# A change to a kernel

A Trainium2 kernel in raw Bass. Each change is traced through the code before it is run; then its result is given, and at the end why.

## The inputs

From the reference program:

~~~python
D_MODEL = 1024
BATCH = 1
SEQ = 256
DEPTH = 1
HG_HEADS = 4
HG_DK = 128
HG_DV = 128
HG_KEY_WIDTH = HG_HEADS * HG_DK
HG_WIDTH = HG_HEADS * HG_DV
HG_CHUNK = 64
MB_HEADS = 8
MB_DH = 64
MB_WIDTH = MB_HEADS * MB_DH
MB_BLOCK = 256
MB_TOPK = 3
MB_QCHUNK = 16
REL_BUCKETS = 32
REL_MAX_DIST = 128
N_GROUPS = 4
EXPERTS_PER_GROUP = 8
N_EXPERTS = N_GROUPS * EXPERTS_PER_GROUP
TOP_K = 2
EXPERT_HIDDEN = 512
MOE_BLOCK = 128
DN_ALPHA = (2.0 * DEPTH) ** 0.25
DN_BETA = (8.0 * DEPTH) ** -0.25
NORM_EPS = 1e-5
IN_SIZES = (HG_KEY_WIDTH, HG_KEY_WIDTH, HG_WIDTH, HG_WIDTH, MB_WIDTH, MB_WIDTH, MB_WIDTH, D_MODEL, D_MODEL)
IN_COLS = sum(IN_SIZES)
DEPTH_2 = 2
FOX_HEADS = 8
FOX_HEAD_DIM = 64
DIFF_HEADS = 4
DIFF_HEAD_DIM = 64
DIFF_V_DIM = 2 * DIFF_HEAD_DIM
FOX_WIDTH = FOX_HEADS * FOX_HEAD_DIM
DIFF_WIDTH = DIFF_HEADS * DIFF_V_DIM
MIX_WIDTH = FOX_WIDTH + DIFF_WIDTH
D_FF = 2816
Q_BLOCK = 128
ROPE_THETA = 10000.0
FFN_RES_WEIGHT = 0.5
IN_COLS_2 = int(sum(IN_SPLITS))
def setup_inputs(seed=0):
    out = dict(first_inputs(seed))
    for name, value in second_inputs(seed + 1).items():
        if name != "x":
            out[name + "_2"] = value
    return out
def setup_inputs(seed=0):
    import zlib
    import numpy as np
    out = dict(_drawn_inputs(seed))
    spreads = {}
    factors = {'lb_logits': 3.875,
     'hg_norm_g': 2.798,
     'rel_bias': 3.114,
     'b_group': 4.058,
     'b_expert': 4.35,
     'ffn1_norm_2': 4.287,
     'lambda_q1_2': 4.528,
     'diff_subln_2': 17.005,
     'ffn2_norm_2': 5.815,
     'final_norm_2': 7.493,
     'mix_norm_2': 2.973,
     'lambda_q2_2': 3.714,
     'lambda_k2_2': 3.305}
    for name, (base, spread) in spreads.items():
        noise = np.random.default_rng([zlib.crc32(name.encode()), seed]).standard_normal(out[name].shape)
        drawn = base * np.exp(spread * noise) if base else spread * noise
        out[name] = __import__('jax').numpy.asarray(drawn.astype(out[name].dtype))
    for name, factor in factors.items():
        out[name] = (out[name] * factor).astype(out[name].dtype)
    return out
~~~

## The kernel

This version passes the check below. Parts that the changes do not touch are left out, as marked.

~~~python
import math
from contextlib import ExitStack
import numpy as np
import concourse.bass as bass
from concourse import mybir
F32 = mybir.dt.float32
F32R = mybir.dt.float32r
I32 = mybir.dt.int32
ALU = mybir.AluOpType
ACT = mybir.ActivationFunctionType
AX = mybir.AxisListType
P = 128
T = 256
TT = T // P
D = 1024
KB = D // P
# ... lines 17 to 20 left out
DH = 64
BUCKETS = 32
MAX_DIST = 128
GROUPS = 4
PER_GROUP = 8
EXPERTS = GROUPS * PER_GROUP
ROUTED = GROUPS + EXPERTS
# ... lines 28 to 47 left out
WIN = 32
# ... lines 49 to 65 left out
SEEN = (slice(0, P), slice(P, 3 * P))
CONSTS = {"ident": P, "ones": P, "tri": P, "tri_strict": P, "band": SUB * SUB,
# ... lines 68 to 73 left out
ROWS = {"b_router": ROUTED}
# ... lines 75 to 80 left out
PAIRS = KB // 2
# ... lines 82 to 102 left out
LAYER_FULL = [n + (ROUNDS if i < EXPERT_SLOTS else 0) for i, n in enumerate(FIRST_FULL)]
FIRST_SPLIT = FIRST_SLOTS - 1
FIRST_H = KB + PAIRS + 2 + KB
class Chain:
# ... lines 107 to 112 left out
    def mark(self, instruction):
        instruction.then_inc(self.sem, 1)
        self.n += 1
    def wait(self):
        self.eng.wait_ge(self.sem, self.n)
# ... lines 118 to 122 left out
def program(nc, x_in, first_w, moe_w, layer_w, consts_in, late_in, iota_in, params_in, rows_in, b_v_in, out):
    ctx = ExitStack()
    with ctx:
        def sb(name, shape, dt=F32):
            return ctx.enter_context(nc.sbuf_tensor(name, shape, dt))
# ... lines 128 to 137 left out
        def S(name):
            if name not in sems:
                sems[name] = ctx.enter_context(nc.semaphore(name))
            return sems[name]
# ... lines 142 to 151 left out
        x_t = sb("x_t", [P, KB, T])
        h_t = sb("h_t", [P, KB, T])
        sq = sb("sq", [P, KB, T])
# ... lines 155 to 194 left out
        band_p = h_t[:, :, :].rearrange("p (r h) t -> p r h t", r=2)
        attended = sq[:, 4:8, :]
        band_rows = stat[:, 0, :]
        hg_scores = h_t[:, 0:6, :].rearrange("p n t -> p (n t)").rearrange("p (h n t) -> p h n t", h=4, n=3)
        wide = h_t[:, :, :].rearrange("p n (d t) -> p n d t", d=SUB)
# ... lines 200 to 203 left out
        after_sums = sq[:, :, :].rearrange("p k t -> p (k t)")
        share, picked_t, y = (after_sums[:, i * T:(i + 1) * T].rearrange("p (s n) -> p s n", s=2) for i in range(3))
        share_t = after_sums[:, 3 * T:4 * T]
        two = {n: after_sums[:, 4 * T + i * P:4 * T + (i + 1) * P] for i, n in enumerate(("sg", "hid", "hid_t"))}
        pick = after_sums[:, 6 * T:6 * T + TT * WIN].rearrange("p (j n) -> p j n", j=TT)
        router_g = probs_t[:, :, :, :].rearrange("p u j t -> p (u j t)")[:, 0:KB * ROUTED]\
# ... lines 210 to 215 left out
        partner = h_t
# ... lines 217 to 221 left out
        ps = [ctx.enter_context(nc.psum_tensor(f"bank{i}", [P, 512], F32)) for i in range(8)]
# ... lines 223 to 261 left out
        def row(name, i, n):
            at = r_at[name][0] + i
            return rows[0:1, at:at + n]
# ... lines 265 to 316 left out
        ones, ident = const("ones"), const("ident")
        seen = probs[:, :, :, :].rearrange("p u j t -> p u (j t)")[:, :, 0:3 * P]
        seen_t = probs_t[:, :, :, :].rearrange("p u j t -> p u (j t)")[:, :, 0:3 * P]
        block = ctx.enter_context(nc.Block())
        @block.sync
        def _(sp):
# ... lines 323 to 326 left out
            sp.dma_start(x_t[:], x_in).then_inc(S("x_loaded"), 16)
# ... lines 328 to 346 left out
            sp.wait_ge(S("logits_done"), 2)
            fill(3, moe_w[3])
            sp.wait_ge(S("meta_ready"), 1)
# ... lines 350 to 380 left out
            for p in range(PAIRS):
                pair = slice(2 * p, 2 * p + 2)
                sp.wait_ge(S("h_made"), 2 * p + 2)
                sp.dma_start(out[:, pair, :], h_t[:, pair, :]).then_inc(S("stored"), 16)
            sp.wait_ge(S("stored"), 16 * PAIRS)
        @block.gpsimd
        def _(pool):
            own = Chain(pool, S("pool_own"))
            pool.memset(h_t[:], 0.0).then_inc(S("band_p_zero"), 1)
# ... lines 390 to 407 left out
            def normalised(layer, n):
                pool.wait_ge(S("pair_recip_ready"), 8 * layer + n + 1)
                first = 2 * (n % 2)
                for unit in (first, first + 1):
# ... lines 412 to 414 left out
                    if n < 4 and unit == first:
                        own.mark(m)
# ... lines 417 to 421 left out
            def squares_folded(value):
                for i in range(2):
                    pool.wait_ge(S("sq_ready"), PAIRS * (1 + value) + 2 * i + 2)
                    a, b = sq[:, 4 * i:4 * i + 2, :], sq[:, 4 * i + 2:4 * i + 4, :]
                    pool.tensor_tensor(a, a, b, ALU.add).then_inc(S("sq_folded"), 1)
            def front_folded(n):
                pool.wait_ge(S("x_updates"), PAIRS * (n - 1) + 2)
                pool.tensor_tensor(h_t[:, 0:2, :], x_t[:, 0:2, :], x_t[:, 2:4, :], ALU.add)\
# ... lines 430 to 432 left out
                    n = CHUNKS * (2 * layer + f) + c
                    pool.wait_ge(S("silu_done"), n + 1)
                    sg = gated[:, n % 2, :]
                    pool.tensor_tensor(sg, sg, stat[:, 3, :], ALU.mult).then_inc(S("silu_scaled"), 1)
            attention()
            pool.wait_ge(S("x_updates"), 2)
            own(pool.tensor_tensor(h_t[:, 0:2, :], x_t[:, 0:2, :], x_t[:, 2:4, :], ALU.add))
            pool.wait_ge(S("x_updates"), 3)
            own(pool.tensor_tensor(h_t[:, 0:2, :], h_t[:, 0:2, :], x_t[:, 4:6, :], ALU.add))
            pool.tensor_tensor(h_t[:, 0, :], h_t[:, 0, :], h_t[:, 1, :], ALU.add).then_inc(S("x_by_pool"), 1)
            pool.wait_ge(S("wide_done"), PAIRS)
            pool.dma_start(iota, iota_in).then_inc(S("iota_loaded"), 16)
            pool.wait_ge(S("sum_ready"), 2)
# ... lines 446 to 452 stand in the diff
                own.mark(pool.tensor_tensor(x_t[:, pair, :], h_t[:, pair, :], by, ALU.mult))
            own.wait()
            for k in range(KB):
                m = pool.tensor_scalar(x_t[:, k, :], x_t[:, k, :], param("ln1_b", k), None, ALU.add)
            m.then_inc(S("x_by_pool"), 1)
            front_folded(2)
            pool.wait_ge(S("x_updates"), 2 * PAIRS)
            pool.dma_start(three["late"], late_in).then_inc(S("late_loaded"), 16)
            for layer in range(LAYERS):
                squares_folded(3 * layer + 1)
                scaled(layer, 0)
                squares_folded(3 * layer + 2)
                for n in range(PAIRED):
# ... lines 466 to 468 left out
        @block.tensor
        def _(pe):
            def half(bank, i, parts=P):
                return ps[bank][0:parts, i * T:(i + 1) * T]
# ... lines 473 to 478 left out
            def second_norm_sums():
                keep_clock(7)
                pe.wait_ge(S("folded"), 3)
                for b in range(2):
                    last = pe.matmul(half(0, 0), ones, h_t[:, b, :], start=b == 0, stop=b == 1)
                last.then_inc(S("sum_ready"), 1)
                keep_clock(9)
                for i, k in enumerate((0, 1, 4, 5)):
                    if i % 2 == 0:
                        pe.wait_ge(S("folded"), 4 + i // 2)
                    for j in range(TT):
                        last = pe.matmul(ps[1][:, j:j + 1], sq[:, k, j * P:(j + 1) * P], ones[:, 0:1],
                                         start=i == j == 0, stop=k == 5, skip_group_check=True)
                last.then_inc(S("sum_ready"), 1)
                spread_factor(1, 2)
            def keep_clock(n, bank=3):
                for _ in range(n):
                    pe.matmul(half(bank, 0), ident, consts[:, 0:T], start=True, stop=True)
# ... lines 497 to 500 left out
            def score(n):
# ... lines 502 to 505 left out
                for j in range(TT):
                    for unit in range(2):
                        rows_of = slice(DH * unit, DH * (unit + 1))
                        last = pe.matmul(ps[2 + unit][:, SEEN[j]], mq[rows_of, n, j * P:(j + 1) * P],
                                         mk[rows_of, n, 0:(j + 1) * P], start=True, stop=True)
                last.then_inc(S("score_done"), 1)
            def turn(n):
# ... lines 513 to 515 left out
                for unit in range(2):
                    for i in range(3):
                        last = pe.transpose(ps[6 + unit][:, i * P:(i + 1) * P],
                                            seen[:, 2 * (n % 2) + unit, i * P:(i + 1) * P], ident)
                last.then_inc(S("turned"), 1)
            def values(n):
# ... lines 522 to 527 left out
                for i in range(TT):
                    for unit in range(2):
                        at = 512 + (2 * n + unit) * DH
                        last = pe.matmul(ps[5][DH * unit:DH * (unit + 1), i * P:T], vtok[:, i, at:at + DH],
                                         seen_t[:, unit, i * T:(i + 1) * T - i * P], start=i == 0, stop=i == TT - 1,
                                         skip_group_check=True)
                last.then_inc(S("o_ready"), 1)
            pe.wait_ge(S("x_loaded"), 16)
            def diagonal(d):
                pe.wait_ge(S("band_p_ready"), d + 1)
                for h in range(HG_HEADS):
                    last = pe.matmul(ps[4][WIN * h:WIN * (h + 1), 0:T], const("one_row")[:, WIN - 1 - d:2 * WIN - 1 - d],
                                     band_p[:, d % 2, h, :], start=d == 0, stop=d == SUB - 1)
                last.then_inc(S("band_done"), 1)
            def turn_band():
                pe.wait_ge(S("band_rows_ready"), 1)
                for j in range(TT):
                    last = pe.transpose(ps[4][:, j * P:(j + 1) * P], band_rows[:, j * P:(j + 1) * P], ident)
                last.then_inc(S("band_turned"), 1)
            def level(m):
# ... lines 548 to 553 left out
                for h in range(HG_HEADS):
                    if m == 3:
                        last = pe.matmul(ps[7][:, h * P:(h + 1) * P], k_hg[:, h, 0:P], q_hg[:, h, P:T],
                                         start=True, stop=True)
                    for j in range(TT if m < 3 else 0):
                        late_t = q_hg[:, h, j * P:(j + 1) * P].rearrange("p (c two l) -> p c two l", two=2, l=n)[:, :, 1, :]
                        at = (2 * h + j) * (P // 2)
                        last = pe.matmul(ps[(2, 3, 6)[m]][:, at:at + P // 2].rearrange("p (c l) -> p c l", l=n),
                                         k_hg[:, h, j * P:(j + 1) * P], late_t, start=True, stop=True)
                last.then_inc(S("level_done"), 1)
            def hg_out():
# ... lines 565 to 567 left out
                for h in range(HG_HEADS):
                    bank = 4 + h // 2
                    pe.matmul(half(bank, h % 2), vtok[:, 0, h * P:(h + 1) * P], hg_scores[:, h, 0:2, :],
                              start=True, stop=False, skip_group_check=True)
                    last = pe.matmul(ps[bank][:, h % 2 * T + P:(h % 2 + 1) * T], vtok[:, 1, h * P:(h + 1) * P],
                                     hg_scores[:, h, 2, :], start=False, stop=True, skip_group_check=True)
                last.then_inc(S("hg_o_ready"), 1)
            def hg_sums():
                pe.wait_ge(S("hg_sq_ready"), 1)
                for n in range(HG_HEADS * TT):
                    last = pe.matmul(ps[3][:, n:n + 1], sq[:, n // 2, n % 2 * P:(n % 2 + 1) * P], ones[:, 0:1],
                                     start=True, stop=True)
                last.then_inc(S("hg_sum_ready"), 1)
            def hg_factors():
                pe.wait_ge(S("factor_ready"), 1)
                for n in range(HG_HEADS * TT):
                    last = pe.matmul(ps[6 + n // 4][:, n % 4 * P:(n % 4 + 1) * P],
                                     diff_stat[:, n:n + 1].to_broadcast([P, P]), ident, start=True, stop=True)
                last.then_inc(S("factor_spread"), 1)
# ... lines 587 to 626 left out
            def column_block(u, side, i, out_ap):
# ... lines 628 to 632 left out
                for k in range(KB):
                    cols = slice((at + k) * P, (at + k + 1) * P)
                    if n == 0:
                        m = pe.matmul(out_ap, first_raw(0)[:, cols], x_t[:, k, :], start=k == 0, stop=k == KB - 1)
# ... lines 637 to 645 left out
            def value_block(u, i):
                n, v = V_FIRST + i, V_ORDER[i]
                pe.wait_ge(S("lo_a_ready"), n)
                for j in range(TT):
                    tokens = slice(j * P, (j + 1) * P)
                    pe.matmul(half(unit_bank(u), j), ones[0:1, :], b_v[:, v * VCOLS:(v + 1) * VCOLS],
                              start=True, stop=False)
                    for k in range(KB):
                        cols = slice(k * VCOLS, (k + 1) * VCOLS)
                        m = product(half(unit_bank(u), j), wide_hi(k)[:, tokens], wide_lo(k)[:, tokens],
# ... lines 656 to 661 left out
            for u, (what, i) in enumerate(units):
                if u == 1:
                    pe.wait_ge(S("h_ready"), KB)
                if u == 2:
                    pe.wait_ge(S("params_loaded"), 16)
                    pe.wait_ge(S("tables_loaded"), 3 * 16)
                    pe.matmul(half(5, 0, 8), param("rel", 0, 8, BUCKETS), const("bucket", BUCKETS),
# ... lines 669 to 674 left out
                else:
                    for side in range(2):
                        column_block(u, side, i + side, half(unit_bank(u), side))
            def ab_side(j, side):
                n = AB_AT + j // 3
                for k in range(4):
                    at = (j % 3 * KB + side * 4 + k) * P
                    m = product(half(j % 4, side), first_hi(n)[:, at:at + P], first_lo(n)[:, at:at + P],
# ... lines 683 to 699 left out
            def out_block(j, k):
                i = OUT_AT + j * KB
                n, at = AB_AT + i // PER_SLOT, (i % PER_SLOT + k) * P
                return product(half(4 + j // 2, j % 2), first_hi(n)[:, at:at + P], first_lo(n)[:, at:at + P],
                               wide_hi(k), wide_lo(k), k == 0 and j % 2 == 0, k == KB - 1, skip_group_check=True)
# ... lines 705 to 709 left out
                out_block(1, k)
            pe.wait_ge(S("h_ready"), FIRST_H)
            out_block(0, KB - 1).then_inc(S("slot_used"), 1)
            out_block(1, KB - 1).then_inc(S("wide_done"), 1)
            for j in range(2, KB):
                if j == 4:
                    pe.wait_ge(S("lo_a_ready"), AB_AT + 4)
                elif j == 7:
                    pe.wait_ge(S("lo_a_ready"), AB_AT + 5)
                for k in range(KB):
                    last = out_block(j, k)
                if j % 2:
                    last.then_inc(S("wide_done"), 1)
# ... lines 723 to 741 stand in the diff
                    for j in range(TT):
# ... lines 743 to 758 stand in the diff
            for j in range(TT):
                for k in range(KB):
# ... lines 761 to 767 stand in the diff
            pe.matmul(ps[3][:, 0:EXPERTS], strict, assigned[:, 0, :], start=True, stop=True)
            pe.matmul(ps[3][:, EXPERTS:2 * EXPERTS], ones, assigned[:, 0, :], start=True, stop=False)
            pe.matmul(ps[3][:, EXPERTS:2 * EXPERTS], strict, assigned[:, 1, :], start=False, stop=True)
            pe.matmul(ps[3][0:EXPERTS, P:2 * P], assigned[:, 0, :], ones, start=True, stop=False)
            pe.matmul(ps[3][0:EXPERTS, P:2 * P], assigned[:, 1, :], ones, start=False, stop=True)\
                .then_inc(S("counts_done"), 1)
            keep_clock(1, 0)
            pe.wait_ge(S("counts_ready"), 1)
            few = strict[0:EXPERTS, 0:EXPERTS]
            pe.matmul(ps[2][:, 160:160 + EXPERTS], counts_t[:, P:2 * P], ident[0:EXPERTS, 0:EXPERTS],
                      start=True, stop=True)
            pe.matmul(ps[2][:, 192:192 + EXPERTS], counts_t[:, P:2 * P], few, start=True, stop=True)\
                .then_inc(S("starts_done"), 1)
            x_tok = vtok
            def combine(start, told=None):
                for side in range(2):
                    for g in range(GROUP):
                        rows_of = slice(WIN * g, WIN * (g + 1))
                        m = pe.matmul(half(4 + g, side), y[rows_of, side, :], share_t[rows_of, :],
                                      start=start and side == 0, stop=True, skip_group_check=True)
                        if told and side:
                            m.then_inc(S(told), 1)
            def expert_weights(n0, at, turn):
                m = n0 + at // SLOT
                if at % SLOT < D:
                    pe.wait_ge(moe_full[m], moe_fills(m) + 16 + 16 * turn)
                    settled(pe)
                return moe_slot(m)[:, at % SLOT:at % SLOT + D]
# ... lines 796 to 801 stand in the diff
                                       max_val=16 * (EXPERTS + ASSIGNED // WIN) + WINDOWS)
                before, passes = packed // 16, packed % 16
                n0 = EXPERT_SLOTS * held
                with pe.Fori(0, passes) as w:
                    pe.wait_ge(S("select_ready"), before + w + 1)
                    settled(pe)
                    for j in range(TT):
                        for g in range(GROUP):
                            m = pe.matmul(ps[2][WIN * g:WIN * (g + 1), 0:T], pick[:, j, :],
                                          x_tok[:, j, T * g:T * (g + 1)], start=j == 0, stop=j == TT - 1)
                    m.then_inc(S("picked_done"), 1)
                    pe.wait_ge(S("picked_ready"), before + w + 1)
                    settled(pe)
# ... lines 815 to 859 left out
            keep_clock(4)
            def norm_sum(value):
                pe.wait_ge(S("sq_summed"), value)
                pe.matmul(half(4, 0), ones, sq[:, 0, :], start=True, stop=True).then_inc(S("sum_ready"), 1)
# ... lines 864 to 868 left out
            def swiglu(layer, f):
# ... lines 870 to 872 left out
                def gate_up(c):
# ... lines 874 to 878 left out
                    for side, k in sorted(order, key=lambda n: n[1]) if c == 0 else order:
# ... lines 880 to 883 left out
                        m = weight_product(half(bank, side), q, (side * KB + k) * P, h_hi[:, k, :], h_lo[:, k, :],
                                           start=side == k == 0, stop=k == KB - 1, skip_group_check=True)
                    m.then_inc(S("a_used"), 1)
                def down(c):
# ... lines 888 to 890 left out
                    for j in range(KB):
                        m = weight_product(half(4 + j // 2, j % 2), q, (2 * KB + j) * P, hid_hi[:, n % 3, :],
                                           hid_lo[:, n % 3, :], start=c == 0 and j % 2 == 0, stop=c == CHUNKS - 1,
                                           skip_group_check=True)
# ... lines 895 to 905 left out
            def mixer(layer):
# ... lines 907 to 913 left out
                def project(u):
# ... lines 915 to 919 left out
                    for part, k in sorted(order, key=lambda n: n[1]) if u == 0 else order:
# ... lines 921 to 925 left out
                        if MIX_ORDER[u][0] == "v":
                            tokens, cols = slice(part * P, (part + 1) * P), slice(k * VCOLS, (k + 1) * VCOLS)
                            m = product(half(bank, part), h_hi[:, k, tokens], h_lo[:, k, tokens],
                                        hi_of(q)[:, cols], lo_of(q)[:, cols], start=first, stop=k == KB - 1)
                        else:
                            m = weight_product(half(bank, part), q, (part * KB + k) * P, h_hi[:, k, :], h_lo[:, k, :],
                                               start=first, stop=k == KB - 1, skip_group_check=True)
# ... lines 933 to 935 left out
                def forget(j, k):
                    if j == k == 0:
                        pe.wait_ge(S("forget_w_ready"), layer + 1)
                    m = pe.matmul(ps[3][:, j * 8:j * 8 + 8], x_t[:, k, j * P:(j + 1) * P], forget_w[:, k, :],
# ... lines 940 to 942 left out
                def factor_per_token():
                    pe.wait_ge(S("r_ready"), layer + 1)
                    for j in range(TT):
                        m = pe.matmul(ps[5][:, j:j + 1], stat[0:1, 3, j * P:(j + 1) * P], ones[0:1, 0:1],
                                      start=True, stop=True)
                    m.then_inc(S("r_turned"), 1)
                def lam_sum():
                    pe.wait_ge(S("lam_ready"), layer + 1)
                    pe.wait_ge(S("r_tok_ready"), layer + 1)
                    pe.matmul(ps[5][:, 256:258], ones[0:DH, :], lams[0:DH, 0:2], start=True, stop=True)\
                        .then_inc(S("lam_done"), 1)
                def cumulated():
# ... lines 955 to 957 left out
                    for copy in range(2):
                        to = slice(DH * copy, DH * copy + 8)
                        pe.matmul(ps[5][to, 0:P], ffs[:, 5, 0, :], tri, start=True, stop=True)
                        pe.matmul(ps[5][to, P:T], ffs[:, 5, 0, :], ones, start=True, stop=False)
# ... lines 962 to 997 left out
                def values(n):
# ... lines 999 to 1002 left out
                    for i in range(TT):
                        of = slice(i * T, (i + 1) * T - i * P)
                        if n < 4:
                            m = pe.matmul(ps[6][:, i * P:T], vtok[:, i, 512 + n * P:512 + (n + 1) * P],
                                          pair_t[n % 2][:, 0, of], start=i == 0, stop=i == TT - 1,
                                          skip_group_check=True)
                        else:
                            for unit in range(2):
                                cols = (2 * (n - 4) + unit) * DH
                                m = pe.matmul(ps[6][DH * unit:DH * (unit + 1), i * P:T], vtok[:, i, cols:cols + DH],
                                              pair_t[n % 2][:, unit, of], start=i == 0, stop=i == TT - 1,
                                              skip_group_check=True)
                    m.then_inc(S("pair_valued"), 1)
                def diff_sums():
                    pe.wait_ge(S("od_sq_ready"), 2 * layer + 2)
                    for n in range(2 * 4):
                        m = pe.matmul(ps[7][:, n:n + 1], sq[:, n // 2, n % 2 * P:(n % 2 + 1) * P], ones[:, 0:1],
# ... lines 1020 to 1031 left out
                def out_part(k):
# ... lines 1033 to 1037 left out
                    for j in range(KB):
# ... lines 1039 to 1042 left out
                        m = weight_product(half(MIXED_BANKS[j // 2], j % 2), q, (side * KB + j) * P,
                                           h_hi[:, k, :], h_lo[:, k, :], start=k == 0 and j % 2 == 0, stop=k == KB - 1,
                                           skip_group_check=True)
# ... lines 1046 to 1099 left out
            for p in range(PAIRS):
                pe.wait_ge(S("sq_ready"), PAIRS * (2 + 3 * LAYERS) + p + 1)
                for k in (2 * p, 2 * p + 1):
                    for j in range(TT):
                        last = pe.matmul(ps[4][:, j:j + 1], sq[:, k, j * P:(j + 1) * P], ones[:, 0:1],
                                         start=k == j == 0, stop=k == KB - 1, skip_group_check=True)
            last.then_inc(S("sum_ready"), 1)
            spread_factor(4, 3)
        @block.scalar
        def _(act):
# ... lines 1110 to 1113 left out
            def squares(waited, value):
                for p in range(PAIRS):
# ... lines 1116 to 1118 left out
                    act.activation(sq[:, pair, :], x_t[:, pair, :], ACT.Square).then_inc(S("sq_ready"), 1)
            def layer_norm_tail(n, b, told, on=None):
                root("var_ready", n + 1, r_tok[:], r_tok[:], "std_ready")
                for k in range(KB):
# ... lines 1123 to 1125 left out
                    m = act.activation(x_t[:, k, :], x_t[:, k, :], ACT.Identity, bias=param(b, k))
# ... lines 1127 to 1150 left out
            for k in range(KB):
                act.copy(wide_hi(k), x_t[:, k, :]).then_inc(S("h_hi_ready"), 1)
# ... lines 1153 to 1170 left out
            def hg_squares():
                act.wait_ge(S("hg_o_ready"), 1)
                for i in range(2):
                    m = act.activation(sq[:, 2 * i:2 * i + 2, :], halves(4 + i), ACT.Square)
# ... lines 1175 to 1212 left out
            def hg_hi(i):
                act.wait_ge(S("hg_normed"), i + 1)
                pair = slice(2 * i, 2 * i + 2)
                act.copy(hi_front[:, pair, :], h_t[:, pair, :]).then_inc(S("h_hi_ready"), 1)
            def mixed_wide_hi(j):
                act.wait_ge(S("mixed_ready"), j + 1)
                act.copy(wide_hi(j), sq[:, j, :]).then_inc(S("h_hi_ready"), 1)
# ... lines 1220 to 1288 left out
            for k in range(4):
                act.activation(h_t[:, k, :], x_t[:, k, :], ACT.Copy, scale=param("ln1_g", k)).then_inc(S("router_in"), 1)
# ... lines 1291 to 1305 left out
            act.wait_ge(S("meta_ready"), 1)
# ... lines 1307 to 1338 left out
            def square(p):
                pair = slice(2 * p, 2 * p + 2)
                act.activation(sq[:, pair, :], x_t[:, pair, :], ACT.Square).then_inc(S("sq_ready"), 1)
            def tokens_hi(value, q_before):
                for p in range(PAIRS):
                    act.wait_ge(S("x_updates"), PAIRS * (1 + value) + p + 1)
# ... lines 1345 to 1348 left out
                    for k in (2 * p, 2 * p + 1):
                        act.activation(h_hi[:, k, :], x_t[:, k, :], ACT.Copy, scale=norm_gain(value, k))\
# ... lines 1351 to 1357 left out
            def swiglu(layer, f):
# ... lines 1359 to 1362 left out
                else:
                    for p in range(PAIRS):
                        act.wait_ge(S("x_updates"), PAIRS * (1 + value) + p + 1)
# ... lines 1366 to 1379 left out
            def mixer(layer):
# ... lines 1381 to 1406 left out
                def diff_squares(i):
                    act.wait_ge(S("pair_out"), PAIRED * layer + 2 * i + 2)
                    act.activation(sq[:, 2 * i:2 * i + 2, :], od[:, 2 * i:2 * i + 2, :], ACT.Square)\
                        .then_inc(S("od_sq_ready"), 1)
                def mixed_hi(lo, hi):
                    act.copy(h_hi[:, lo:hi, :], h_t[:, lo:hi, :]).then_inc(S("mix_hi_ready"), 1)
# ... lines 1413 to 1471 left out
            def normed_hi(k):
                act.activation(h_hi[:, k, :], x_t[:, k, :], ACT.Identity, scale=norm_gain(1, k),
# ... lines 1474 to 1478 left out
            layer_norm_tail(2, "ln2_b", "x_updates", normed_hi)
# ... lines 1480 to 1484 left out
            for p in range(PAIRS):
                act.wait_ge(S("x_updates"), PAIRS * (2 + 3 * LAYERS) + p + 1)
                square(p)
            root("var_ready", 4 + 3 * LAYERS, r_tok[:], r_tok[:], "std_ready")
        @block.vector
        def _(dve):
# ... lines 1491 to 1524 left out
            def update(value, p, x_by, by, banks=(4, 5, 6, 7)):
                dve.wait_ge(S("wide_done"), PAIRS * (value - 1) + p + 1)
                xb, pb = x_t[:, 2 * p:2 * p + 2, :], halves(banks[p])
# ... lines 1528 to 1531 left out
                m.then_inc(S("x_updates"), 1)
# ... lines 1533 to 1546 left out
            def rms_factor(value):
                dve.wait_ge(S("sum_ready"), 4 + value)
# ... lines 1549 to 1551 left out
            def squares_summed(value):
                dve.wait_ge(S("sq_folded"), 2 * value)
                own(tt(sq[:, 0:2, :], sq[:, 0:2, :], sq[:, 4:6, :], ALU.add))
                tt(sq[:, 0, :], sq[:, 0, :], sq[:, 1, :], ALU.add).then_inc(S("sq_summed"), 1)
            def tokens_lo(value, k):
                dve.wait_ge(S("h_hi_ready"), FIRST_H + KB * (value - 1) + k + 1)
                if value == 1:
                    dve.wait_ge(S("x_updates"), 2 * PAIRS + k // 2 + 1)
                stt(h_lo[:, k, :], x_t[:, k, :], norm_gain(value, k), h_hi[:, k, :].bitcast(F32),
# ... lines 1561 to 1573 left out
            def factor_of_tokens(bank, sums, n):
                dve.wait_ge(S("sum_ready"), sums)
# ... lines 1576 to 1579 left out
            def second_norm():
                dve.wait_ge(S("x_updates"), 2 * PAIRS)
                own(tt(h_t[:, 2:4, :], x_t[:, 4:6, :], x_t[:, 6:8, :], ALU.add))
                dve.wait_ge(S("x_by_pool"), 3)
                tt(h_t[:, 0:2, :], h_t[:, 0:2, :], h_t[:, 2:4, :], ALU.add).then_inc(S("folded"), 1)
                lo_a(0, slice(0, D))
                dve.wait_ge(S("sum_ready"), 3)
                for p in range(PAIRS):
                    pair = x_t[:, 2 * p:2 * p + 2, :]
                    stt(pair, over(ps[0][:, 0:T], 2), -1.0 / D, pair, ALU.mult, ALU.add).then_inc(S("centred"), 1)
                for i in range(2):
                    dve.wait_ge(S("sq_ready"), PAIRS + 2 * i + 2)
                    a, b = sq[:, 4 * i:4 * i + 2, :], sq[:, 4 * i + 2:4 * i + 4, :]
                    tt(a, a, b, ALU.add).then_inc(S("folded"), 1)
                lo_a(0, slice(D, PART_A * P))
                dve.wait_ge(S("sum_ready"), 4)
# ... lines 1596 to 1600 left out
                for k in range(KB):
                    stt(x_t[:, k, :], x_t[:, k, :], param("ln2_g", k), ps[1][:, T:2 * T], ALU.mult, ALU.mult)\
# ... lines 1603 to 1609 left out
            for k in range(KB):
                dve.wait_ge(S("h_hi_ready"), k + 1)
                tt(wide_lo(k), x_t[:, k, :], wide_hi(k).bitcast(F32), ALU.subtract).then_inc(S("h_ready"), 1)
# ... lines 1613 to 1650 left out
            def block_decays():
                own(dve.tensor_copy(g[:, :, 0], q[:, :, 0]))
                own.mark(tt(q, g, over(f[:, :, 0], SUB, 2), ALU.mult))
                w = subs(sq[:, 0:4, :])
# ... lines 1655 to 1657 left out
                own.mark(tt(k[:, :, 0:SUB - 1], k[:, :, 0:SUB - 1], w[:, :, 0:SUB - 1], ALU.mult))
# ... lines 1659 to 1674 left out
            def next_level(m):
# ... lines 1676 to 1680 left out
                if m < 3:
                    own.mark(tt(decays[:, m % 2, 0:2 * T // n], total[:, :, 0], total[:, :, 1], ALU.mult))
                own.mark(tt(late_q[:, :, 1, :], late_q[:, :, 1, :], over(total[:, :, 0], n, 2), ALU.mult))
# ... lines 1684 to 1688 left out
            def hg_gated():
                dve.wait_ge(S("hg_sq_ready"), 1)
                for h in range(HG_HEADS):
                    own.mark(stt(grow[:, h, :], ps[4 + h // 2][:, h % 2 * T:(h % 2 + 1) * T], param("hg_g", h),
# ... lines 1693 to 1699 left out
            def hg_norm(i):
                if i == 0:
                    dve.wait_ge(S("factor_spread"), 1)
                    own.wait()
                pair = slice(2 * i, 2 * i + 2)
                tt(h_t[:, pair, :], grow[:, pair, :], halves(6 + i), ALU.mult).then_inc(S("hg_normed"), 1)
            def hg_lo(i):
                dve.wait_ge(S("h_hi_ready"), KB + PAIRS + i + 1)
                pair = slice(2 * i, 2 * i + 2)
                tt(lo_front[:, pair, :], h_t[:, pair, :], hi_front[:, pair, :].bitcast(F32), ALU.subtract)\
                    .then_inc(S("h_ready"), 1)
            def mix(j):
                dve.wait_ge(S("ab_done"), j + 1)
                own(tt(sq[:, j, :], ps[j % 4][:, 0:T], gate_rows(j), ALU.mult))
                own(tt(stat[:, j % 2, :], ps[j % 4][:, T:2 * T], gate_rows(KB + j), ALU.mult))
                tt(sq[:, j, :], sq[:, j, :], stat[:, j % 2, :], ALU.add).then_inc(S("mixed_ready"), 1)
            def mixed_wide_lo(j):
                dve.wait_ge(S("h_hi_ready"), FIRST_H - KB + j + 1)
                tt(wide_lo(j), sq[:, j, :], wide_hi(j).bitcast(F32), ALU.subtract).then_inc(S("h_ready"), 1)
# ... lines 1719 to 1794 left out
            mixed_wide_lo(6)
            mixed_wide_lo(7)
            split_lo(21)
            raw_router = first_raw(FIRST_SLOTS - 1)[:, ROUTER_AT:ROUTER_AT + KB * ROUTED]
            own.mark(tt(router_g, raw_router.rearrange("p (k n) -> p k n", k=KB),
                        over(params[:, p_at["ln1_g"][0]:p_at["ln1_g"][0] + KB], ROUTED, 2), ALU.mult))
            residual(1, ALPHA, 1.0)
            dve.wait_ge(S("sum_ready"), 1)
            for p in range(PAIRS):
                pair = x_t[:, 2 * p:2 * p + 2, :]
                stt(pair, over(ps[0][:, 0:T], 2), -1.0 / D, pair, ALU.mult, ALU.add).then_inc(S("centred"), 1)
            for i in range(2):
                dve.wait_ge(S("sq_ready"), 2 * i + 2)
# ... lines 1808 to 1815 stand in the diff
            ts(r_tok[:], ps[1][:, 0:TT], 1.0 / D, EPS, ALU.mult, ALU.add).then_inc(S("var_ready"), 1)
            dve.wait_ge(S("std_ready"), 2)
            dve.reciprocal(r_tok[:], r_tok[:]).then_inc(S("factor_ready"), 1)
            def table(at, n):
                return routing[:, at:at + TT * n].rearrange("p (j n) -> p j n", j=TT)
            logits, e1, e2 = table(64, ROUTED), table(192, EXPERTS), table(256, EXPERTS)
            masked, keyed, rank_of = table(320, EXPERTS), table(384, EXPERTS), table(448, EXPERTS)
            shares = table(832, EXPERTS)
            chosen, keyed_g, shifted = table(512, GROUPS), table(544, GROUPS), table(896, GROUPS)
            penalty = table(576, GROUPS)
            gmax, rank, gsum, pgrp = (routing[:, a:a + TT] for a in (608, 610, 612, 614))
            top1, top2, den, w1, w2 = (routing[:, a:a + TT] for a in (616, 618, 620, 622, 624))
            second = routing[:, 960:960 + TT]
            assigned = table(0, EXPERTS)
            def first_of(values, best, rev, key, where):
                own(tt(key, values, over(best, values.shape[2], 2), ALU.is_equal))
                own(tt(key, key, over(rev, TT), ALU.mult))
# ... lines 1833 to 1838 stand in the diff
                             ALU.mult, ALU.add))
            own.wait()
            lg = logits[:, :, 0:GROUPS]
            own(dve.tensor_reduce(gmax, lg, AX.X, ALU.max))
            tt(shifted, lg, over(gmax, GROUPS, 2), ALU.subtract).then_inc(S("group_shifted"), 1)
            first_of(lg, gmax, const("rev_group"), keyed_g, chosen)
            own(ts(penalty, chosen, -2.0 * NEG, NEG, ALU.mult, ALU.add))
            le = logits[:, :, GROUPS:].rearrange("p j (g e) -> p j g e", g=GROUPS)
            me = masked.rearrange("p j (g e) -> p j g e", g=GROUPS)
            own(tt(me, le, over(penalty, PER_GROUP, 3), ALU.min))
            own(dve.tensor_reduce(top1, masked, AX.X, ALU.max))
            first_of(masked, top1, const("rev_expert"), keyed, e1)
            own(stt(masked, e1, 3.0 * NEG, masked, ALU.mult, ALU.add))
# ... lines 1852 to 1869 left out
            ts(passes, const("ones", EXPERTS), cnt[:, 1:2], None, ALU.add).then_inc(S("counts_ready"), 1)
# ... lines 1871 to 1879 left out
            own.mark(stt(packed_f, before_f, 16.0, passes_f, ALU.mult, ALU.add))
            own.wait()
            dve.tensor_copy(meta[0:1, EXPERTS:2 * EXPERTS], before_f)
            dve.tensor_copy(meta[0:1, 0:EXPERTS], packed_f).then_inc(S("meta_ready"), 1)
            dve.wait_ge(S("iota_loaded"), 16)
            dve.wait_ge(S("meta_ready"), 1)
            with dve.Fori(0, EXPERTS) as e:
# ... lines 1887 to 1889 left out
                with dve.Fori(0, passes_r) as w:
# ... lines 1891 to 1898 left out
                    m.then_inc(S("select_ready"), 1)
# ... lines 1900 to 1924 left out
            def swiglu(layer, f):
                at = LAYER_SLOTS * layer + FFN2_AT * f
                value = 3 * layer + 1 + 2 * f
                squares_summed(value)
# ... lines 1929 to 1945 left out
            def mixer(layer):
# ... lines 1947 to 1953 left out
                def rope(i):
                    dve.wait_ge(partner_landed[i % 2], 4 * 16 * (2 * layer + i // 2 + 1))
                    pair, other = qk[:, 2 * i:2 * i + 2, :], partner[:, 2 * i:2 * i + 2, :]
                    own.mark(tt(other, other, over(late("sin"), 2), ALU.mult))
# ... lines 1958 to 1985 left out
                def output(n):
                    dve.wait_ge(S("pair_valued"), PAIRED * layer + n + 1)
                    dst = od[:, n, :] if n < 4 else h_t[:, n, :]
# ... lines 1989 to 1995 left out
                def diff_norm(i):
                    dve.wait_ge(S("od_factors"), 2 * layer + i + 1)
                    pair = slice(2 * i, 2 * i + 2)
                    stt(h_t[:, pair, :], od[:, pair, :], lams[:, 5:6], halves(7), ALU.mult, ALU.mult)\
                        .then_inc(S("diff_made"), 1)
                def mixed_lo(n, lo, hi):
                    dve.wait_ge(S("mix_hi_ready"), 5 * layer + n)
                    tt(h_lo[:, lo:hi, :], h_t[:, lo:hi, :], h_hi[:, lo:hi, :].bitcast(F32), ALU.subtract)\
                        .then_inc(S("mix_in_ready"), 1)
                squares_summed(value)
# ... lines 2006 to 2018 left out
                for j in range(TT):
                    m = stt(ffs[:, 0, j, :], ps[3][:, 8 * j:8 * j + 8], r_tok[:, j:j + 1],
                            late("fbias")[:, b_at:b_at + 8], ALU.mult, ALU.add)
                    own.mark(m)
                own.wait()
# ... lines 2024 to 2101 left out
            for k in range(KB):
                stt(h_t[:, k, :], x_t[:, k, :], param("final", k), ps[4][:, T:2 * T], ALU.mult, ALU.mult)\
                    .then_inc(S("h_made"), 1)
def constant_tables():
# ... lines 2106 to 2108 left out
    half = BUCKETS // 2
    d = np.maximum(bucket, 1).astype(np.float32)
    log_part = half + (np.log(d / np.float32(half)) / np.float32(math.log(MAX_DIST / half))
                       * np.float32(BUCKETS - half)).astype(np.int32)
    bucket = np.where(bucket < half, bucket, np.minimum(log_part, BUCKETS - 1))
# ... lines 2114 to 2117 left out
    tables = {
        "ident": np.eye(P), "ones": np.ones((P, P)), "tri": idx[:, None] <= idx[None, :],
# ... lines 2120 to 2156 left out
def layouts(i):
# ... lines 2158 to 2168 left out
    router = np.concatenate([i["w_group"][0], i["w_expert"][0]], axis=1).reshape(KB, P, ROUTED).transpose(1, 0, 2)
# ... lines 2170 to 2178 left out
    for n in range(LAYERS):
# ... lines 2180 to 2191 left out
        for u, (what, j) in enumerate(MIX_ORDER):
            j = int(j)
            layer_w[m + u] = v[j] if what == "v" else slots(flat(heads[what][0][:, j], heads[what][1][:, j]), 1)[0]
        for j, ks in enumerate(((4, 5), (6, 7), (0, 1), (2, 3))):
# ... lines 2196 to 2200 left out
    for n in range(LAYERS):
        lam = np.zeros((P, 4), np.float32)
        for c, name in enumerate(("lambda_q1_2", "lambda_k1_2", "lambda_q2_2", "lambda_k2_2")):
# ... lines 2204 to 2231 left out
~~~

## The check

Each version is built for the chip and then run in the instruction-level simulator with its race detector on. The run must end, and the outputs must be finite and agree with the reference within bounds. A version can fail by a data race, a semaphore race, a deadlock, NaN or inf, wrong values, a read of memory that it has not written, or a refusal by the build. The simulator fills memory that was never written with NaN and refuses most reads of bytes that still belong to an earlier tile.

## Change 1, to the kernel above

~~~diff
--- before.py
+++ after.py
@@ -446,7 +446,7 @@
             pool.memset(y, 0.0)
             pool.memset(share_t, 0.0).then_inc(S("combine_zero"), 1)
             pool.wait_ge(S("router_in"), 5)
-            pool.wait_ge(S("meta_ready"), 1)
+            pool.wait_ge(S("select_ready"), 1)
             for p in range(PAIRS):
                 pair = slice(2 * p, 2 * p + 2)
                 by = stat[:, 1:2, :].to_broadcast([P, 2, T])
@@ -723,19 +723,18 @@
                 elif j == 6:
                     last.then_inc(S("slot_used"), 1)
             pe.wait_ge(S("x_by_pool"), 1)
-            for i, block in enumerate((h_t[:, 0, :], x_t[:, KB - 2, :], x_t[:, KB - 1, :])):
-                if i == 1:
-                    pe.wait_ge(S("x_updates"), PAIRS)
-                last = pe.matmul(half(0, 0), ones, block, start=i == 0, stop=i == 2)
-            last.then_inc(S("sum_ready"), 1)
             def router(k):
                 at = ROUTER_AT + k * ROUTED
                 return first_raw(FIRST_SLOTS - 1)[:, at:at + ROUTED]
-            for k in range(KB):
+            def router_constant(k):
                 pe.matmul(ps[3][:, 400:400 + ROUTED], param("ln1_b", k).to_broadcast([P, P]), router(k),
                           start=k == 0, stop=False)
-            pe.matmul(ps[3][:, 400:400 + ROUTED], ones[0:1, :], row("b_router", 0, ROUTED), start=False, stop=True)\
-                .then_inc(S("logits_done"), 1)
+            pe.matmul(half(0, 0), ones, h_t[:, 0, :], start=True, stop=False)
+            keep_clock(1)
+            pe.wait_ge(S("x_updates"), PAIRS)
+            pe.matmul(half(0, 0), ones, x_t[:, KB - 2, :], start=False, stop=False)
+            pe.matmul(half(0, 0), ones, x_t[:, KB - 1, :], start=False, stop=True).then_inc(S("sum_ready"), 1)
+            keep_clock(2)
             def logits_of(p):
                 pe.wait_ge(S("centred"), p + 1)
                 for k in (2 * p, 2 * p + 1):
@@ -743,16 +742,24 @@
                         m = pe.matmul(ps[2][:, j * ROUTED:(j + 1) * ROUTED], x_t[:, k, j * P:(j + 1) * P],
                                       router_g[:, k, :], start=k == j == 0, stop=k == KB - 1, skip_group_check=True)
                 return m
-            for p in range(PAIRS - 1):
-                logits_of(p)
-            for i, k in enumerate((0, 1, 4, 5)):
-                if i % 2 == 0:
-                    pe.wait_ge(S("folded"), i // 2 + 1)
-                for j in range(TT):
-                    last = pe.matmul(ps[1][:, j:j + 1], sq[:, k, j * P:(j + 1) * P], ones[:, 0:1],
-                                     start=i == j == 0, stop=k == 5, skip_group_check=True)
-            last.then_inc(S("sum_ready"), 1)
-            logits_of(PAIRS - 1).then_inc(S("logits_done"), 1)
+            def squares_summed(i):
+                pe.wait_ge(S("folded"), i + 1)
+                for k in (4 * i, 4 * i + 1):
+                    for j in range(TT):
+                        m = pe.matmul(ps[1][:, j:j + 1], sq[:, k, j * P:(j + 1) * P], ones[:, 0:1],
+                                      start=k == j == 0, stop=k == 5, skip_group_check=True)
+                return m
+            logits_of(0)
+            logits_of(1)
+            keep_clock(1)
+            squares_summed(0)
+            logits_of(2)
+            squares_summed(1).then_inc(S("sum_ready"), 1)
+            logits_of(3).then_inc(S("logits_done"), 1)
+            for k in range(KB):
+                router_constant(k)
+            pe.matmul(ps[3][:, 400:400 + ROUTED], ones[0:1, :], row("b_router", 0, ROUTED), start=False, stop=True)\
+                .then_inc(S("logits_done"), 1)
             pe.wait_ge(S("router_in"), 4)
             pe.wait_ge(S("scaled"), 4)
             spread_factor(1, 1)
@@ -761,7 +768,7 @@
                     last = pe.transpose(ps[4 + 2 * j + k // 4][:, k % 4 * P:(k % 4 + 1) * P],
                                         h_t[:, k, j * P:(j + 1) * P], ident)
             last.then_inc(S("x_tok_done"), 1)
-            keep_clock(2, 0)
+            keep_clock(3, 0)
             pe.wait_ge(S("assigned_ready"), 1)
             assigned = routing[:, 0:TT * EXPERTS].rearrange("p (j e) -> p j e", j=TT)
             strict = const("tri_strict")
@@ -796,6 +803,7 @@
             pe.wait_ge(S("x_tok_ready"), 1)
             pe.wait_ge(S("combine_zero"), 1)
             combine(True)
+            keep_clock(3, 0)
             pe.wait_ge(S("meta_ready"), 1)
             def expert(turn, held):
                 packed = pe.value_load(meta[0:1, bass.ds(EXPERT_SETS * turn + held, 1)], min_val=1,
@@ -1808,8 +1816,6 @@
                 a, b = sq[:, 4 * i:4 * i + 2, :], sq[:, 4 * i + 2:4 * i + 4, :]
                 tt(a, a, b, ALU.add).then_inc(S("folded"), 1)
             router_bias = routing[:, 964:964 + ROUTED]
-            dve.wait_ge(S("logits_done"), 1)
-            own.mark(dve.tensor_copy(router_bias, ps[3][:, 400:400 + ROUTED]))
             for k in range(4, KB):
                 ts(h_t[:, k, :], x_t[:, k, :], param("ln1_g", k), None, ALU.mult).then_inc(S("scaled"), 1)
             dve.wait_ge(S("sum_ready"), 2)
@@ -1833,6 +1839,8 @@
                 own(dve.tensor_reduce(rank, key, AX.X, ALU.max))
                 own(tt(where, key, over(rank, values.shape[2], 2), ALU.is_equal))
             dve.wait_ge(S("logits_done"), 2)
+            own.mark(dve.tensor_copy(router_bias, ps[3][:, 400:400 + ROUTED]))
+            own.wait()
             dve.wait_ge(S("factor_ready"), 2)
             for j in range(TT):
                 own.mark(stt(logits[:, j, :], ps[2][:, j * ROUTED:(j + 1) * ROUTED], r_tok[:, j:j + 1], router_bias,
~~~

### Trace

1. Hunks in order.
   - Pool: the wait before the `x_t` rewrite changes from `meta_ready` 1 to `select_ready` 1.
   - PE, sums: the loop over three blocks is unrolled onto `half(0, 0)`, with `keep_clock` (bank 3) between and after. The router constants (bank 3, columns 400:436) move behind the logits.
   - PE, squares: the bank 1 sums split into `squares_summed(0)` and `(1)` around `logits_of(2)`. The two `logits_done` increments swap meaning.
   - PE: `keep_clock(2, 0)` becomes `(3, 0)`, and a new `keep_clock(3, 0)` follows `combine(True)`.
   - DVE: the `logits_done` 1 wait is removed and the `router_bias` copy moves after the `logits_done` 2 wait, with `own.wait()` added.

2. Pool, deadlock. Can `select_ready` reach 1 without Pool's next work? DVE increments it in its `Fori` loop, after `dve.wait_ge(S("iota_loaded"), 16)` and its own `meta_ready` wait. Pool issues the iota DMA before this wait, and `combine_zero` is also incremented before it. PE's `combine(True)` needs `combine_zero` and `x_tok_ready`, neither of which stands after the Pool wait. What Pool does next feeds `x_by_pool`, whose next printed consumer is `second_norm`, after the expert loop. The interior of the select loop (1891 to 1898) is left out; the printed lines show no edge from Pool's `x_t` work into it. At least one pass always exists, because 256 tokens each choose two experts.

3. Pool, lost ordering. Did `meta_ready` 1 cover something that `select_ready` 1 does not? DVE waits on `meta_ready` 1 itself before entering the loop, so any `select_ready` increment follows the `meta_ready` increment. The new wait is strictly stronger. The write to `x_t` must follow PE's `logits_of` reads: DVE passed `logits_done` 2 before it routed. `stat[:, 1:2, :]` is still guarded by `router_in` 5. Every increment of `select_ready` in the printed lines is DVE's, so the threshold 1 has one meaning.

4. Bank 0 group. `half(0, 0)` runs start True/stop False on `h_t[:, 0, :]`, then False/False on `x_t` 6, then False/True on `x_t` 7. Between the first two stands `keep_clock(1)`, whose matmul has `start=True`. Does it clear the open group's bits? Its default is `bank=3`, and the Trainium skill's PSUM page says that such a start clears bits only in the output's own 2 KiB bank. Bank 0 keeps its bits. The `x_by_pool` 1 wait stands unchanged above the first matmul, and `x_updates` PAIRS stands before the two `x_t` reads.

5. Bank 3 hazards of the default `keep_clock`. Is some engine still reading bank 3? DVE's `mix(3)` and `mix(7)` read `ps[3]`, and their results pass through `mixed_ready`, `wide_lo` and `h_ready`; PE waited `h_ready >= FIRST_H` before `out_block(0, KB - 1)`. So those reads are over. Could `keep_clock` wipe the router constants instead? All three default-bank calls here, `keep_clock(1)`, `(2)` and `(1)`, precede `router_constant(0)`. From k=0 (start True) through k=7 to the `b_router` row (stop True) nothing else is issued, so the nine products accumulate in one bank 3 group.

6. Bank 3 after the group. DVE now copies `ps[3][:, 400:436]` late, while PE runs on. PE's next instructions are `spread_factor(1, 1)`, named for bank 1 (its body is left out), transposes into banks `4 + 2 * j + k // 4` = 4 to 7, and `keep_clock(3, 0)` in bank 0. The next visible bank 3 write is `ps[3][:, 0:EXPERTS]`, behind `assigned_ready` 1, which DVE can give only after using the logits built from the copied bias. No collision on the printed lines.

7. Bank 1 squares. `squares_summed(0)` takes k=0,1 after `folded` 1, with start only at k=j=0; column 1 then finds a clear bit and overwrites. `squares_summed(1)` takes k=4,5 after `folded` 2, stopping at 5. These are the same planes as the old `(0, 1, 4, 5)`. The interleaved `logits_of(2)` uses bank 2 and does not touch bank 1. `sum_ready` 2 fires after the last sq read, and Pool's memsets of `y` and `share_t` in sq wait for it.

8. PE/DVE cycle check. DVE gives all four `centred` after `sum_ready` 1, then folds after `sq_ready` 2 and 4, scales, and waits `sum_ready` 2. PE needs `centred` 1 and 2, `folded` 1, `centred` 3, then `folded` 2, and gives `sum_ready` 2. DVE then makes `var_ready` and `factor_ready` 2 before its `logits_done` 2 wait. PE reaches `logits_done` 2 with no wait after `centred` 4. No edge closes a loop.

9. The removed `logits_done` 1 wait. Did it protect the `ts(h_t[:, k, :], x_t[:, k, :], ...)` scaling? The scaling reads `x_t` planes that DVE itself wrote when centring, and the vector page warns that same-engine order does not make that safe. DVE has waited `sq_ready` 4 by then, which ScalarE reaches only after squaring the centred pairs. PE's read of `h_t[:, 0, :]` finished before `sum_ready` 1. The old increment came before centring in PE's program, so it gave nothing more.

10. Reused storage for the moved constants. Are the raw router columns still there? Sync refills with `fill(3, moe_w[3])` only after `logits_done` 2; now that second increment sits on the last constant matmul, and the skill's tensor page says that matmuls complete in program order. `param("ln1_b", k)` is still read later by Pool. Any other writer of that slot or of `rows` would be in omitted lines; none is shown.

11. DVE copy. `router_bias` is `routing[:, 964:1000]`; `second` is 960:962 and `shifted` 896:904, so there is no overlap. `own.mark` then `own.wait()` orders the copy before the `stt` that reads it. That `stt` has one PSUM tensor, `ps[2]`, with `router_bias` in SBUF. `logits_done` 2 now means both sums are final; no DVE wait for 1 remains that could read bias too early.

12. The added clock-keepers. `keep_clock(3, 0)` after `combine(True)` writes bank 0. The last printed reader of `ps[0]` before it is the centring, done by `centred` 4; `combine` itself writes bank 4 upward. The expert matmuls follow on the same queue. The operands `ident` and `consts[:, 0:T]` are loaded tables.

13. Weighing. No fault stands. The riskiest access is DVE's late read of bank 3 columns 400:436 while PE proceeds. It is closed on one side by the `logits_done` 2 increment on the final bias matmul and on the other by `pe.wait_ge(S("assigned_ready"), 1)`. The remaining doubt is in omitted lines (`spread_factor`, the select loop). The forecast is that it passes.

Verdict before the run: it passes the check (chance of passing: 88 in 100).

### Result

The version passed the check.

## Why change 1 passed

A near version failed with a data race:

~~~text
PsumBankConflict: PSUM bank conflict (core 0): DVE READ(bank7) and the earlier PE WRITE(bank7) both use PSUM bank 7, partitions 0-31, and nothing orders them: the earlier instruction is PE instruction #1577 and engine DVE is only synchronized with PE instructions through #1575.
Prior Instruction I-2651 :  PE Matmult out=[dt.float32@bank7_set:[[512, 128], [1, 256]]] in=[dt.float32@consts_set:[[1142, 128], [1, 256]], dt.float32@consts_set:[[1142, 128], [1, 128]]] start_tensor_calc=True stop_tensor_calc=True tile_size=(128, 128) tile_position=(0, 0) 
[cut]
~~~

From that version to this one:

~~~diff
--- before.py
+++ after.py
@@ -731,9 +731,9 @@
                           start=k == 0, stop=False)
             pe.matmul(half(0, 0), ones, h_t[:, 0, :], start=True, stop=False)
-            keep_clock(1, 7)
+            keep_clock(1)
             pe.wait_ge(S("x_updates"), PAIRS)
             pe.matmul(half(0, 0), ones, x_t[:, KB - 2, :], start=False, stop=False)
             pe.matmul(half(0, 0), ones, x_t[:, KB - 1, :], start=False, stop=True).then_inc(S("sum_ready"), 1)
-            keep_clock(2, 7)
+            keep_clock(2)
             def logits_of(p):
                 pe.wait_ge(S("centred"), p + 1)
@@ -752,5 +752,5 @@
             logits_of(0)
             logits_of(1)
-            keep_clock(1, 7)
+            keep_clock(1)
             squares_summed(0)
             logits_of(2)
~~~

The change adds `keep_clock(1)` between `pe.matmul(half(0, 0), ones, h_t[:, 0, :], start=True, stop=False)` and `pe.wait_ge(S("x_updates"), PAIRS)`. At that point PE has not yet waited for DVE's last `x_updates`, so the clock matmul must go to a bank that DVE has finished with. The default in `def keep_clock(n, bank=3)` meets this. DVE's bank 3 reads in `mix(3)` and `mix(7)` precede the `h_ready` increments that PE awaited with `pe.wait_ge(S("h_ready"), FIRST_H)`. Bank 3 also leaves the open sum in bank 0 untouched.

The near version wrote `keep_clock(1, 7)` there. `out_block(7, k)` puts its result in bank `4 + 7 // 2` = 7. `update` lets DVE read that bank once `wide_done` is reached. The message says DVE is synchronized with PE only through #1575, while the clock matmul is #1577. That fits the last `out_block` matmul, the `h_t[:, 0, :]` matmul and then `keep_clock`. The DVE side is likely `update` for p = 3, since the message prints no DVE instruction.

The deciding rule, two engines on one PSUM bank and the same partitions with nothing ordering them, comes from the message. The Trainium skill's PSUM page agrees, per bank and 32-partition quadrant.

On a chip. No chip run of this version is shown, and a pass in the simulator leaves that open.

The trace in hindsight. The forecast was right. Step 5 decided it: it asked whether DVE still read bank 3 at the added clock matmuls and closed that with `h_ready >= FIRST_H`, which recounts to 8 + 4 + 2 + 8 = 22. Step 4 rightly kept the bank 0 group intact. Step 13 ranked the late read of `ps[3][:, 400:400 + ROUTED]` above the clock matmul's bank, which is where the near version broke; the reason was nevertheless already in step 5. Steps 2, 6, 9 and 10 rest partly on left-out lines: the select loop, `spread_factor`, ScalarE's waits and the slot reuse. The pass settles those doubts for the simulator only.

To carry over. When a filler matmul is added before PE's wait on a consumer, check that its PSUM bank is not one that the consumer may still be reading after the last semaphore that PE gave it.
